# A change to a kernel

A Trainium2 kernel in Tile for eight cores. Each change is traced through the code before it is run; then its result is given, and at the end why.

## The inputs

From the reference program:

~~~python
D_MODEL = 1024
BATCH = 1
SEQ = 1024
DEPTH = 1
GDN_HEADS = 8
GDN_DK = 128
GDN_DV = 128
CONV_K = 4
CHUNK = 64
DSA_HEADS = 8
DSA_DH = 128
KV_RANK = 256
IDX_HEADS = 8
IDX_DIM = 64
TOPK_MAX = 256
Q_BLOCK = 128
NUM_BUCKETS = 32
MAX_DISTANCE = 128
EPS = 1e-6
GDN_W = GDN_HEADS * GDN_DV
DSA_W = DSA_HEADS * DSA_DH
SPLITS = (GDN_HEADS * GDN_DK, GDN_HEADS * GDN_DK, GDN_W,
          GDN_W, GDN_HEADS, GDN_HEADS,
          DSA_W, KV_RANK, DSA_W,
          IDX_HEADS * IDX_DIM, IDX_DIM, IDX_HEADS,
          2 * D_MODEL)
PROJ_W = sum(SPLITS)
kernel_name = 'hybrid_gdn_dsa_gated_merge_block'
_drawn_inputs = setup_float32
def setup_float32(seed: int = 0) -> dict:
    key = jax.random.key(0)
    ks = jax.random.split(key, 20)
    nrm = jax.random.normal
    D = D_MODEL
    x = nrm(ks[0], (BATCH, SEQ, D), jnp.float32)
    c = nrm(ks[1], (BATCH, D), jnp.float32)
    norm_g = 1.0 + 0.02 * nrm(ks[2], (DEPTH, D), jnp.float32)
    w_ada = nrm(ks[3], (DEPTH, D, 3 * D), jnp.float32) * D ** -0.5
    b_ada = 0.01 * nrm(ks[4], (DEPTH, 3 * D), jnp.float32)
    w_in = nrm(ks[5], (DEPTH, D, PROJ_W), jnp.float32) * D ** -0.5
    conv_w = nrm(ks[6], (DEPTH, CONV_K, 2 * GDN_HEADS * GDN_DK + GDN_W), jnp.float32) * CONV_K ** -0.5
    a_log = jnp.log(jax.random.uniform(ks[7], (DEPTH, GDN_HEADS), jnp.float32, 1.0, 16.0))
    dt = jnp.exp(jax.random.uniform(ks[8], (DEPTH, GDN_HEADS), jnp.float32,
                                    math.log(1e-3), math.log(1e-1)))
    dt_bias = jnp.log(jnp.expm1(dt))
    gdn_norm_g = 1.0 + 0.02 * nrm(ks[9], (DEPTH, GDN_DV), jnp.float32)
    w_o_gdn = nrm(ks[10], (DEPTH, GDN_W, D), jnp.float32) * GDN_W ** -0.5
    kv_norm_g = 1.0 + 0.02 * nrm(ks[11], (DEPTH, KV_RANK), jnp.float32)
    w_uk = nrm(ks[12], (DEPTH, KV_RANK, DSA_HEADS, DSA_DH), jnp.float32) * KV_RANK ** -0.5
    w_uv = nrm(ks[13], (DEPTH, KV_RANK, DSA_HEADS, DSA_DH), jnp.float32) * KV_RANK ** -0.5
    w_o_dsa = nrm(ks[14], (DEPTH, DSA_W, D), jnp.float32) * DSA_W ** -0.5
    w_out = nrm(ks[15], (DEPTH, D, D), jnp.float32) * D ** -0.5
    rel_bias = 0.5 * nrm(ks[16], (NUM_BUCKETS, DSA_HEADS), jnp.float32)
    final_g = 1.0 + 0.02 * nrm(ks[17], (D,), jnp.float32)
    return {'x': x, 'c': c, 'norm_g': norm_g, 'w_ada': w_ada, 'b_ada': b_ada, 'w_in': w_in,
            'conv_w': conv_w, 'a_log': a_log, 'dt_bias': dt_bias, 'gdn_norm_g': gdn_norm_g,
            'w_o_gdn': w_o_gdn, 'kv_norm_g': kv_norm_g, 'w_uk': w_uk, 'w_uv': w_uv,
            'w_o_dsa': w_o_dsa, 'w_out': w_out, 'rel_bias': rel_bias, 'final_g': final_g}
def setup_float32(seed=0):
    import zlib
    import numpy as np
    out = dict(_drawn_inputs(seed))
    spreads = {}
    factors = {'norm_g': 5.61,
     'b_ada': 6.559,
     'gdn_norm_g': 28.98,
     'kv_norm_g': 8.0,
     'rel_bias': 3.61,
     'final_g': 7.96}
    for name, (base, spread) in spreads.items():
        noise = np.random.default_rng([zlib.crc32(name.encode()), seed]).standard_normal(out[name].shape)
        drawn = base * np.exp(spread * noise) if base else spread * noise
        out[name] = __import__('jax').numpy.asarray(drawn.astype(out[name].dtype))
    for name, factor in factors.items():
        out[name] = (out[name] * factor).astype(out[name].dtype)
    return out
def setup_inputs():
    return {k: jnp.asarray(v).astype(jnp.bfloat16) for k, v in setup_float32(0).items()}
~~~

## The kernel

This version passes the check below. Parts that the changes do not touch are left out, as marked.

~~~python
import math
import numpy as np
import concourse.bass as bass
from concourse import mybir
dt = mybir.dt
F32, BF, HF = dt.float32, dt.bfloat16, dt.float16
ALU = mybir.AluOpType
ACTF = mybir.ActivationFunctionType
AX = mybir.AxisListType
GROUPS = [list(range(8))]
NEG = -1.0e30
EPS = 1e-6
N_BISECT = 12
def input_shard_spec():
    eight = ("core_a", "core_b", "hbm")
    return {
        "w_ada": (None, None, eight),
        "b_ada": (None, eight),
        "a_log": (None, eight),
        "dt_bias": (None, eight),
    }
def _bucket(n):
    n = max(n, 0)
    if n < 16:
        return n
    v = 16 + int(np.float32(np.log(np.float32(n) / np.float32(16.0))) / np.float32(math.log(8.0)) * np.float32(16))
    return min(v, 31)
def _consts():
    i = np.arange(128)
    ident = np.eye(128, dtype=np.float32)
    tri = (i[:, None] <= i[None, :]).astype(np.float32)
    c32 = np.concatenate([ident, tri], 1)
    lv = []
    for s in (1, 2, 4, 8, 16, 32, 64):
        j, k = i[:, None], i[None, :]
        m = ((j // (2 * s) == k // (2 * s)) & ((j // s) % 2 == 0) & ((k // s) % 2 == 1)).astype(np.float32)
        lv.append(m)
    lv = np.concatenate(lv, 1).astype(np.float16)
    oh = np.zeros((8, 32, 376), np.float32)
    for c in range(8):
        for u in range(376):
            n = 128 + 8 * 15 + c - u
            if n >= 0:
                oh[c, _bucket(n), u] = 1.0
    tpos = (8 * i[:, None] + np.arange(8)[None, :]).astype(np.float32)
    sel = np.zeros((8, 16, 2), np.float16)
    for c in range(8):
        sel[c, c, 0] = 1
        sel[c, 8 + c, 1] = 1
    e48 = (np.arange(48)[:, None] % 16 == np.arange(16)[None, :]).astype(np.float16)
    return c32, lv, oh.astype(np.float16), tpos, sel, e48
def kernel(tc, ins, outs):
    nc = tc.nc
    c32_np, lv_np, oh_np, tpos_np, sel_np, e48_np = _consts()
    c32_d = nc.inline_tensor(c32_np, name="kc32")
    lv_d = nc.inline_tensor(lv_np, name="klv")
    oh_d = nc.inline_tensor(oh_np, name="koh")
    tpos_d = nc.inline_tensor(tpos_np, name="ktpos")
    sel_d = nc.inline_tensor(sel_np, name="ksel")
    e48_d = nc.inline_tensor(e48_np, name="ke48")
    x = ins["x"][0]
    w_in = ins["w_in"][0]
    wink = w_in.rearrange("(k p) n -> p k n", p=128)
    import contextlib
    es = contextlib.ExitStack()
    with es:
        const = es.enter_context(tc.sbuf_pool(name="const", bufs=1))
        wp = es.enter_context(tc.sbuf_pool(name="wp", bufs=1))
        act = es.enter_context(tc.sbuf_pool(name="act", bufs=1))
        ar = es.enter_context(tc.sbuf_pool(name="ar", bufs=1))
        wk = es.enter_context(tc.sbuf_pool(name="wk", bufs=2))
        ps = es.enter_context(tc.psum_pool(name="ps", bufs=3))
        psw = es.enter_context(tc.psum_pool(name="psw", bufs=2))
        QO, UO, CO = 30720, 38912, 45088
        def mm(tag="d"):
            return ps.tile([128, 512], F32, name="mm" + tag, tag=tag)
        def mmh(tag="d"):
            return ps.tile([128, 1024], HF, name="mmh" + tag, tag=tag)
        def half():
            return psw.tile([128, 512], F32, name="w", tag="w")
        dma = nc.sync.dma_start
        pid = nc.sync.partition_id()
        adma = nc.scalar.dma_start
        wrm = const.tile([128, 1], F32, name="wrm")
        nc.vector.memset(wrm[:], 0.0)
        nc.scalar.activation(wrm[:], wrm[:], ACTF.Silu)
        vec = const.tile([8, 128], BF, name="vec")
        dma(out=vec[:], in_=ins["c"].rearrange("o (k p) -> (o k) p", p=128))
        c32 = const.tile([128, 256], F32, name="c32")
        dma(out=c32[:], in_=c32_d[:, :])
        ident = c32[:, 0:128]
        tri = c32[:, 128:256]
        wada = wp.tile([128, 8, 384], BF, name="wada", offset=0)
        wav = ins["w_ada"][0].rearrange("(k p) n -> p k n", p=128)
        dma(out=wada[:, 0:4], in_=wav[:, 0:4])
        xo = act.tile([128, 1024], BF, name="xo")
        dma(out=xo[:], in_=x.rearrange("(l r) d -> l r d", r=8)[:, bass.ds(pid, 1), :].rearrange("l r d -> l (r d)"))
        dma(out=wada[:, 4:8], in_=wav[:, 4:8])
        vec1 = const.tile([14, 128], BF, name="vec1")
        adma(out=vec1[8:11], in_=ins["b_ada"].rearrange("o (k p) -> (o k) p", p=128))
        adma(out=vec1[0:8], in_=ins["norm_g"].rearrange("o (k p) -> (o k) p", p=128))
        adma(out=vec1[11:13], in_=ins["kv_norm_g"].rearrange("o (k p) -> (o k) p", p=128))
        adma(out=vec1[13:14], in_=ins["gdn_norm_g"][:, :])
        gate0 = []
        gateh = []
        gate1 = []
        gate2 = []
        gate3 = []
        wkv = wp.tile([128, 8, 272], BF, name="wkv", offset=6144)
        dma(out=wkv[:, :, 0:256], in_=wink[:, :, 5136:5392])
        wg = wp.tile([128, 8, 8, 128], BF, name="wg", offset=20992)
        wgv = w_in[:, 0:4096].rearrange("(k p) (g h n) -> p k g h n", p=128, g=4, h=8)
        dma(out=wg[:, :, 1], in_=wgv[:, :, 1, bass.ds(pid, 1), :].rearrange("p k h n -> p k (h n)"))
        wki = wp.tile([128, 8, 2, 64], BF, name="wki", offset=10752)
        gate0.append(dma(out=wki[:, :, 0], in_=wink[:, :, 6928:6992]))
        gate0.append(dma(out=wkv[:, :, 256:272], in_=wink[:, :, 4096:4112]))
        alog = const.tile([128, 2], BF, name="alog")
        adma(out=alog[:, 0:1], in_=ins["a_log"][:, :].broadcast_to([128, 1]))
        adma(out=alog[:, 1:2], in_=ins["dt_bias"][:, :].broadcast_to([128, 1]))
        rb = const.tile([32, 2, 8], BF, name="rb")
        adma(out=rb[:, 0], in_=ins["rel_bias"][:, :])
        adma(out=rb[:, 1], in_=ins["rel_bias"][31:32, :].broadcast_to([32, 8]))
        tpos = const.tile([128, 1], F32, name="tpos")
        dma(out=tpos[:], in_=tpos_d[:, bass.ds(pid, 1)])
        sel = const.tile([16, 2], HF, name="sel")
        dma(out=sel[:], in_=sel_d[bass.ds(pid, 1), :, :].rearrange("o p n -> (o p) n"))
        oh = const.tile([32, 376], HF, name="oh")
        dma(out=oh[:], in_=oh_d[bass.ds(pid, 1), :, :].rearrange("o p n -> (o p) n"))
        vec2 = const.tile([12, 128], BF, name="vec2")
        conv_v = ins["conv_w"][0].rearrange("j (g h n) -> j g h n", g=3, h=8)
        for j in range(4):
            dma(out=vec2[3 * j:3 * j + 3],
                in_=conv_v[j, :, bass.ds(pid, 1), :].rearrange("g h n -> (g h) n"))
        gateh.append(dma(out=wg[:, :, 0], in_=wgv[:, :, 0, bass.ds(pid, 1), :].rearrange("p k h n -> p k (h n)")))
        wqi = wp.tile([128, 8, 512], BF, name="wqi", offset=12800)
        gate1.append(dma(out=wqi[:], in_=wink[:, :, 6416:6928]))
        wwi = wp.tile([128, 8, 8], BF, name="wwi")
        dma(out=wwi[:], in_=wink[:, :, 6992:7000])
        for g in (2,):
            (gate0 if g == 0 else gate3).append(dma(out=wg[:, :, g], in_=wgv[:, :, g, bass.ds(pid, 1), :].rearrange("p k h n -> p k (h n)")))
        e48 = const.tile([48, 16], HF, name="e48")
        dma(out=e48[:], in_=e48_d[:, :])
        lv = const.tile([128, 7, 128], HF, name="lv")
        dma(out=lv[:], in_=lv_d.rearrange("p (s n) -> p s n", s=7))
        late = gate2
        late.append(dma(out=wg[:, :, 4], in_=w_in[:, 4112:5136].rearrange("(k p) (h n) -> p k h n", p=128, h=8)[:, :, bass.ds(pid, 1), :].rearrange("p k h n -> p k (h n)")))
        wuk = wp.tile([128, 2, 128], BF, name="wuk", offset=57856)
        late.append(dma(out=wuk[:], in_=ins["w_uk"][0].rearrange("(t p) h d -> p t h d", p=128)[:, :, bass.ds(pid, 1), :].rearrange("p t h d -> p t (h d)")))
        late.append(dma(out=wg[:, :, 3], in_=wgv[:, :, 3, bass.ds(pid, 1), :].rearrange("p k h n -> p k (h n)")))
        late.append(dma(out=wg[:, :, 5], in_=w_in[:, 5392:6416].rearrange("(k p) (h n) -> p k h n", p=128, h=8)[:, :, bass.ds(pid, 1), :].rearrange("p k h n -> p k (h n)")))
        glv = w_in[:, 7000:9048].rearrange("(k p) (g h n) -> p k g h n", p=128, g=2, h=8)
        for g in range(2):
            late.append(dma(out=wg[:, :, 6 + g], in_=glv[:, :, g, bass.ds(pid, 1), :].rearrange("p k h n -> p k (h n)")))
        wuv = wp.tile([128, 2, 8, 128], BF, name="wuv", offset=53760)
        late.append(dma(out=wuv[:], in_=ins["w_uv"][0].rearrange("(t p) h d -> p t h d", p=128)))
        def wsq(n, o):
            v = ins[n][0].rearrange("(k p) n -> p k n", p=128)
            t = wp.tile([128, 8, 1024], BF, name=n, offset=o)
            for j in range(4):
                late.append(dma(out=t[:, 2 * j:2 * j + 2], in_=v[:, 2 * j:2 * j + 2]))
            return t
        wod = wsq("w_o_dsa", 0)
        wog = wsq("w_o_gdn", 37376)
        fg = const.tile([128, 1024], BF, name="fg")
        late.append(dma(out=fg[:], in_=ins["final_g"].rearrange("(o n) -> o n", o=1).broadcast_to([128, 1024])))
        wout = wsq("w_out", 20992)
        def gate(dmas, on):
            for d in dmas:
                tc.add_manual_dep(d.ins, on.ins.name, mybir.DependencyInfo(mybir.DependencyClass.Sync, mybir.DependencyReason.DATA), reason="hold for the exchange")
        mhalf = const.tile([128, 16], F32, name="mhalf")
        nc.gpsimd.memset(mhalf[:], -0.5)
        identh = const.tile([128, 128], HF, name="identh")
        nc.vector.tensor_copy(identh[:], ident)
        identb = const.tile([128, 128], BF, name="identb")
        nc.vector.tensor_copy(identb[:], ident)
        negm = const.tile([128, 128], BF, name="negm")
        nc.vector.tensor_scalar(negm[:], tri, -1.0, -NEG, ALU.add, ALU.mult)
        ones32 = const.tile([128, 128], F32, name="ones32")
        nc.gpsimd.memset(ones32[:], 1.0)
        ones1 = const.tile([128, 1], BF, name="ones1")
        nc.gpsimd.memset(ones1[:], 1.0)
        io8 = const.tile([128, 8], F32, name="io8")
        nc.gpsimd.iota(io8[:], pattern=[[1, 8]], base=0, channel_multiplier=0, allow_small_or_imprecise_dtypes=True)
        p2 = const.tile([128, N_BISECT + 1], F32, name="p2")
        for n in range(N_BISECT + 1):
            nc.gpsimd.memset(p2[:, n:n + 1], 0.5 ** n)
        esel = const.tile([128, 8, 8, 16], BF, name="esel")
        nc.gpsimd.tensor_copy(esel[:], identb[:].rearrange("p (b q) -> p b q", q=16).unsqueeze(2).broadcast_to([128, 8, 8, 16]))
        cols = const.tile([128, 34], F32, name="cols")
        pv = mmh()
        nc.tensor.transpose(pv[:, 0:8].bitcast(BF), vec[:], identb[0:8, 0:8])
        nc.vector.tensor_copy(cols[:, 0:8], pv[:, 0:8].bitcast(BF))
        sc = const.tile([128, 8], HF, name="sc")
        nc.scalar.activation(sc[:], cols[:, 0:8], ACTF.Silu)
        pv1 = mmh()
        nc.tensor.transpose(pv1[:, 0:14].bitcast(BF), vec1[:], identb[0:14, 0:14])
        nc.vector.tensor_copy(cols[:, 8:22], pv1[:, 0:14].bitcast(BF))
        def gather(dst, src, pat="R p f -> S p R f", rearr=False, stream=None, ns=None):
            with tc.collective(replica_groups=GROUPS, shared_outs=[dst], sems=1, stream=stream) as cc:
                (r,) = cc.sems
                kw = {"rearrange": pat} if rearr else {"repeat": pat}
                inc = cc.remote_dma_broadcast_einops(dst, src, remote_sem=r, **kw)
                cc.wait_inc(r, inc, acquire=[dst], expected_ns=ns)
        def rstd(out, ss, n, scale, eps):
            t = wk.tile([128, n], F32, name="rst%d" % n, tag="rst")
            nc.vector.tensor_scalar(t[:], ss, scale, eps, ALU.mult, ALU.add)
            nc.gpsimd.tensor_tensor(out, t[:], mhalf[:, 0:n], ALU.pow)
        junk = ar.tile([128, 1024], BF, name="junk", offset=QO)
        ssx = act.tile([128, 2], F32, name="ssx")
# ... lines 210 to 212 left out
        rx = act.tile([128, 1], F32, name="rx")
        rstd(rx[:], ssx[:, 0:1], 1, 1.0 / 1024, EPS)
        xr = wk.tile([128, 1024], F32, name="xr", tag="f4", bufs=2)
        nc.vector.tensor_scalar(xr[:], xo[:], rx[:], None, ALU.mult)
        xT = ar.tile([128, 1024], HF, name="xT", offset=QO + 2048)
# ... lines 218 to 226 left out
        hTa = ar.tile([128, 8, 1024], HF, name="hTa", offset=0)
        gather(hTa[:], xT[:], stream="h", ns=6500)
        pm = mm()
        for j in range(3):
            for k in range(8):
                nc.tensor.matmul(pm[:, j:j + 1], wada[:, k, 128 * j:128 * j + 128], sc[:, k:k + 1], start=(k == 0), stop=(k == 7))
        mod_own = const.tile([128, 3], F32, name="mod_own")
        mo = nc.vector.tensor_add(mod_own[:], pm[:, 0:3], cols[:, 16:19])
        gate(gate0, mo)
        mod = const.tile([128, 8, 3], F32, name="mod")
        gather(mod[:], mod_own[:], ns=1200)
        modf = mod[:].rearrange("p r j -> p (r j)")
        gg = const.tile([128, 8], F32, name="gg")
        nc.vector.scalar_tensor_tensor(gg[:], modf[:, 8:16], 1.0, cols[:, 8:16], ALU.add, ALU.mult)
        alf = act.tile([128, 2], F32, name="alf")
        nc.gpsimd.tensor_copy(alf[:], alog[:])
        ea = act.tile([128, 1], F32, name="ea")
        nc.scalar.activation(ea[:], alf[:, 0:1], ACTF.Exp)
        nc.scalar.activation(wrm[:], ea[:], ACTF.Silu)
        hT = act.tile([128, 8, 128], HF, name="hT")
# ... lines 247 to 253 left out
        gsm = const.tile([128, 8], HF, name="gsm")
        nc.gpsimd.tensor_scalar(gsm[:], modf[:, 16:24], 0.25, 0.0, ALU.mult, ALU.add)
        gd = nc.dram_tensor("gate_row", (1024,), HF)
        dma(out=gd.rearrange("(k p) -> p k", p=128), in_=gsm[:])
        gr = act.tile([128, 1024], HF, name="gr")
        late.append(dma(out=gr[:], in_=gd.rearrange("(o n) -> o n", o=1).broadcast_to([128, 1024])))
        nc.gpsimd.tensor_copy(wki[:, :, 1], wki[:, :, 0])
        kvo = act.tile([128, 512], HF, name="kvo")
# ... lines 262 to 272 left out
        ssc = act.tile([128, 1], F32, name="ssc")
        nc.scalar.activation(junk[:, 0:256], pc[:, 0:256], ACTF.Square, accum_out=ssc[:])
        rc = act.tile([128, 1], F32, name="rc")
        rstd(rc[:], ssc[:], 1, 1.0 / 256, EPS)
        ckn = act.tile([128, 256], F32, name="ckn")
# ... lines 278 to 284 left out
        kva = ar.tile([128, 8, 512], HF, name="kva", offset=16384)
        gather(kva[:], kvo[:], stream="kv", ns=3500)
        kvn = kva[:].rearrange("p r (s b q) -> p s b r q", s=4, b=8)
        ckN = act.tile([128, 2, 8, 128], HF, name="ckN")
        for t in range(2):
            nc.gpsimd.tensor_copy(ckN[:, t].rearrange("p b (r q) -> p b r q", r=8), kvn[:, t])
        kiN = act.tile([128, 8, 128], HF, name="kiN")
        nc.scalar.copy(kiN[:].rearrange("p b (r q) -> p b r q", r=8), kvn[:, 2])
        abN = act.tile([16, 8, 128], HF, name="abN")
# ... lines 294 to 297 left out
        for kt in (1, 3):
            v = hTa[:, :, 128 * kt:128 * kt + 128]
            nc.gpsimd.tensor_scalar(v, v, gg[:, kt:kt + 1], modf[:, kt:kt + 1], ALU.mult, ALU.add)
        with tc.issue_after(last.ins):
            for kt in (5, 6, 7):
                v = hTa[:, :, 128 * kt:128 * kt + 128]
# ... lines 304 to 307 left out
        rbd = const.tile([32, 8], HF, name="rbd")
        nc.vector.tensor_sub(rbd[:], rb[:, 0], rb[:, 1])
        rsel = ar.tile([32, 16 * 129], HF, name="rsel", offset=CO)
# ... lines 311 to 317 left out
        bias = const.tile([128, 256], HF, name="bias")
        nc.vector.tensor_copy(bias[:].rearrange("p (a r q) -> p a r q", a=2, r=8), pb[:, 0:256].rearrange("p (a q r) -> p a r q", a=2, r=8))
        dg = ar.tile([128, 12, 128], HF, name="dg", offset=CO + 4224)
        for i in range(12):
            nc.gpsimd.tensor_scalar(dg[:, i], identh[:], cols[:, 22 + i:23 + i], 0.0, ALU.mult, ALU.add)
        up = ar.tile([128, 3, 1028], HF, name="up", offset=UO)
        nc.gpsimd.memset(up[:, :, 0:4], 0.0)
        qkv = ar.tile([128, 4, 1024], HF, name="qkv", offset=QO)
        lastm = [None]
        def proj(g, hf, tag="d"):
            p = mm(tag)
            for k in range(8):
                m = nc.tensor.matmul(p[:].rearrange("p (r n) -> p r n", r=4), wg[:, k, g], hTa[:, 4 * hf:4 * hf + 4, 128 * k:128 * k + 128], start=(k == 0), stop=(k == 7))
            lastm[0] = m
            return p
        with tc.issue_after(lkv.ins):
            for g in (1, 0):
                upv = up[:, g, 4:1028].rearrange("p (b q r) -> p r b q", b=8, r=8)
# ... lines 336 to 342 left out
        with tc.issue_after(lastq.ins):
            qiT = act.tile([128, 4, 128], HF, name="qiT")
# ... lines 345 to 352 left out
            wis = act.tile([128, 8], F32, name="wis")
            nc.vector.tensor_copy(wis[:], pwi[:, 0:8])
            wab = act.tile([128, 8], F32, name="wab")
            nc.vector.tensor_scalar(wab[:], wis[:], -1.0, None, ALU.mult)
            nc.vector.tensor_max(wab[:], wab[:], wis[:])
            wsg = act.tile([128, 8], F32, name="wsg")
            nc.vector.tensor_scalar(wsg[:], wis[:], 0.0, None, ALU.is_ge)
            nc.vector.tensor_scalar(wsg[:], wsg[:], 2.0, -1.0, ALU.mult, ALU.add)
            dsg = act.tile([128, 8, 128], HF, name="dsg")
            for h in range(8):
                nc.gpsimd.tensor_scalar(dsg[:, h], identh[:], wsg[:, h:h + 1], 0.0, ALU.mult, ALU.add)
            kidx = wk.tile([128, 1024], F32, name="kidx", tag="f4", bufs=2)
            nc.gpsimd.iota(kidx[:].rearrange("p (b r q) -> p b r q", b=8, r=8), pattern=[[128, 8], [1, 8], [8, 16]], base=0, channel_multiplier=0, allow_small_or_imprecise_dtypes=True)
            cmask = const.tile([128, 1024], BF, name="cmask")
            nc.vector.tensor_scalar(cmask[:], kidx[:], tpos[:], -NEG, ALU.is_gt, ALU.mult)
        sps = [half(), half()]
        for hf in range(2):
            for h in range(0, 8, 2):
# ... lines 371 to 374 left out
                for j in range(2):
                    rl = wk.tile([128, 512], HF, name="rl", tag="rl", bufs=3)
# ... lines 377 to 381 left out
        rmx = act.tile([128, 1], F32, name="rmx")
        rmn = act.tile([128, 1], F32, name="rmn")
        rm2 = act.tile([128, 4], F32, name="rm2")
# ... lines 385 to 389 left out
        tsb = wk.tile([128, 1024], F32, name="tsb", tag="f4", bufs=2)
# ... lines 391 to 394 left out
        dcol = act.tile([128, N_BISECT + 1], F32, name="dcol")
        ncol = act.tile([128, N_BISECT + 1], F32, name="ncol")
        rng = act.tile([128, 1], F32, name="rng")
# ... lines 398 to 400 left out
        mid = act.tile([128, 1], F32, name="mid")
        nc.vector.tensor_copy(mid[:], dcol[:, 1:2])
        cnt = act.tile([128, 1], F32, name="cnt")
        stp = act.tile([128, 1], F32, name="stp")
        jc = act.tile([128, 1024], dt.uint8, name="jc")
# ... lines 406 to 410 left out
        usb = wk.tile([128, 1024], F32, name="usb", tag="f4", bufs=2)
# ... lines 412 to 415 left out
        m8 = act.tile([128, 8], F32, name="m8")
        nc.vector.max(m8[:], usb[:])
        j8 = act.tile([128, 8], F32, name="j8")
        thr = act.tile([128, 1], F32, name="thr")
        nc.vector.scalar_tensor_tensor(j8[:], io8[:], cnt[:], m8[:], ALU.is_equal, ALU.mult, accum_out=thr[:])
        mb = act.tile([128, 1024], BF, name="mb")
# ... lines 422 to 434 left out
        zz = act.tile([128, 2, 8], F32, name="zz")
        nc.vector.tensor_scalar(zz[:, 0], pabv[:, 0], alf[:, 1:2], None, ALU.add)
        nc.vector.tensor_scalar(zz[:, 1], pabv[:, 1], -1.0, None, ALU.mult)
        za = act.tile([128, 2, 8], F32, name="za")
        nc.vector.scalar_tensor_tensor(za[:], zz[:], -1.0, zz[:], ALU.mult, ALU.max)
        nc.scalar.activation(za[:], za[:], ACTF.Tanh, scale=0.5)
        epst = const.tile([128, 1], F32, name="epst")
        nc.gpsimd.memset(epst[:], EPS)
        halft = const.tile([128, 1], F32, name="halft")
        nc.gpsimd.memset(halft[:], 0.5)
        sq = ar.tile([128, 2, 1024], BF, name="sq", offset=CO + 8192)
# ... lines 446 to 457 left out
        with tc.issue_after(lsil.ins):
            nc.scalar.activation(za[:], za[:], ACTF.Ln, scale=0.5, bias=halft[:])
            sp = act.tile([128, 2, 8], F32, name="sp")
# ... lines 461 to 464 left out
            dd = act.tile([128, 2, 8], F32, name="dd")
            nc.vector.tensor_scalar(dd[:].rearrange("p a b -> p (a b)"), pdc[:, 0:16], ea[:], -1.0, ALU.mult, ALU.mult)
            ds = act.tile([128, 8], F32, name="ds")
            nc.gpsimd.tensor_tensor(ds[:], dd[:, 0], sp[:, 1], ALU.subtract)
            lss = act.tile([128, 2, 8], F32, name="lss")
            nc.scalar.activation(lss[:].rearrange("p a b -> p (a b)"), pss[:, 0:16], ACTF.Ln, bias=epst[:])
            gp = nc.gpsimd
            hk = act.tile([128, 8], F32, name="hk")
            lcat = act.tile([128, 3, 8], F32, name="lcat")
            lk = act.tile([128, 8], F32, name="lk")
# ... lines 475 to 479 left out
            l3 = act.tile([128, 3, 16], BF, name="l3")
            lr = act.tile([128, 2, 16], F32, name="lr")
# ... lines 482 to 490 left out
            lT = act.tile([48, 128], BF, name="lT")
            nc.scalar.copy(lT[:], plt[0:48, 0:128].bitcast(BF))
            ecat = act.tile([128, 4, 8], F32, name="ecat")
            nc.scalar.activation(ecat[:, 0:3], lcat[:, 0:3], ACTF.Exp)
            nc.scalar.activation(ecat[:, 3], dd[:, 1], ACTF.Exp)
            beta = act.tile([128, 8], F32, name="beta")
            nc.scalar.activation(beta[:], sp[:, 1], ACTF.Exp, scale=-1.0)
        Yf = ar.tile([128, 8, 128], HF, name="Yf", offset=CO)
        atT = ar.tile([128, 8, 128], HF, name="atT", offset=CO + 2048)
        id4 = identh[:].unsqueeze(1).broadcast_to([128, 4, 128])
        def expo(which, hf, tag):
            pe = mm(tag)
            for b4 in range(4):
                b = 4 * hf + b4
                o = pe[:, 128 * b4:128 * b4 + 128]
                nc.tensor.matmul(o, e48[:, 8 * which + b:8 * which + b + 1].broadcast_to([48, 128]), lT[:], start=True, stop=False)
                nc.tensor.matmul(o, identb[:], negm[:], start=False, stop=True)
            e = wk.tile([128, 512], F32, name="eE", tag="eE", bufs=3)
            for b4 in range(4):
                b = 4 * hf + b4
                nc.scalar.activation(e[:, 128 * b4:128 * b4 + 128], pe[:, 128 * b4:128 * b4 + 128], ACTF.Exp, bias=lk[:, b:b + 1])
            return e
        bX, bY, bB = [None, None], [None, None], [None, None]
        for hf in range(2):
# ... lines 515 to 519 left out
            B = wk.tile([128, 4, 128], HF, name="B", tag="B", bufs=2)
            nc.vector.tensor_mul(B[:].rearrange("p a b -> p (a b)"), pkk[:], e[:])
            bB[hf] = B
            B0 = wk.tile([128, 4, 128], HF, name="B0", tag="B0", bufs=2)
# ... lines 524 to 527 left out
            X = wk.tile([128, 4, 128], HF, name="X", tag="X", bufs=4)
            nc.vector.tensor_sub(X[:], id4, p1[:].rearrange("p (a b) -> p a b", a=4))
            Y = wk.tile([128, 4, 128], HF, name="Y", tag="Y", bufs=4)
            nc.gpsimd.tensor_sub(Y[:], id4, B0[:])
            bX[hf], bY[hf] = X, Y
        vb = ar.tile([128, 8, 128], HF, name="vb", offset=CO + 4096)
        kbe = ar.tile([128, 8, 128], HF, name="kbe", offset=CO + 6144)
        kd = ar.tile([128, 8, 128], HF, name="kd", offset=CO + 8192)
        for s in range(1, 7):
            for hf in range(2):
                X, Y = bX[hf], bY[hf]
                Bs = wk.tile([128, 4, 128], HF, name="Bs", tag="Bs", bufs=5)
# ... lines 540 to 543 left out
                M1 = wk.tile([128, 4, 128], HF, name="M1", tag="M1", bufs=2)
# ... lines 545 to 550 left out
                if s < 6:
# ... lines 552 to 555 left out
                    Xn = wk.tile([128, 4, 128], HF, name="X", tag="X", bufs=4)
                    nc.vector.tensor_add(Xn[:].rearrange("p a b -> p (a b)"), X[:].rearrange("p a b -> p (a b)"), pX[:])
                    Yn = wk.tile([128, 4, 128], HF, name="Y", tag="Y", bufs=4)
# ... lines 559 to 582 left out
        nWT = ar.tile([128, 8, 128], HF, name="nWT", offset=CO + 10240)
        for hf in range(2):
            pw = mm("g")
            for b4 in range(4):
                b = 4 * hf + b4
                nc.tensor.matmul(pw[:, 128 * b4:128 * b4 + 128], kbe[:, b], Yf[:, b], start=True, stop=True)
            nc.scalar.activation(nWT[:, 4 * hf:4 * hf + 4].rearrange("p a b -> p (a b)"), pw[:], ACTF.Copy, scale=-1.0)
        og = ar.tile([128, 8, 128], F32, name="og", offset=UO)
        ro = act.tile([128, 8], F32, name="ro")
        on = ar.tile([128, 8, 128], HF, name="on", offset=CO + 6144)
        oas = ar.tile([128, 8, 128], BF, name="oas", offset=UO + 4096)
        jg = act.tile([128, 128], BF, name="jg")
        oss = act.tile([128, 8], F32, name="oss")
        S16 = None
        S32 = None
        for b in range(8):
            pvn = mm("g")
            nc.tensor.matmul(pvn[:, 0:128], Yf[:, b], vb[:, b], start=True, stop=(b == 0))
            if b > 0:
                nc.tensor.matmul(pvn[:, 0:128], nWT[:, b], S16[:], start=False, stop=True)
            vn = wk.tile([128, 128], HF, name="vn", tag="vn")
            nc.scalar.copy(vn[:], pvn[:, 0:128])
            po = mm("g")
            nc.tensor.matmul(po[:, 0:128], atT[:, b], vn[:], start=True, stop=True)
            if b > 0:
                nc.tensor.matmul(po[:, 128:256], qkv[:, 0, 128 * b:128 * b + 128], S16[:], start=True, stop=True)
                o1 = wk.tile([128, 128], F32, name="o1", tag="o1")
                nc.scalar.activation(o1[:], po[:, 128:256], ACTF.Copy, scale=ecat[:, 1, b:b + 1])
                nc.vector.tensor_add(og[:, b], o1[:], po[:, 0:128])
            else:
                nc.vector.tensor_copy(og[:, b], po[:, 0:128])
            nc.scalar.activation(jg[:], og[:, b], ACTF.Square, accum_out=oss[:, b:b + 1])
            if b < 7:
                pS = mm("g")
                nc.tensor.matmul(pS[:, 0:128], kd[:, b], vn[:], start=True, stop=True)
                n16 = wk.tile([128, 128], HF, name="S16", tag="S16")
                n32 = wk.tile([128, 128], F32, name="S32", tag="S32")
                if b == 0:
                    nc.vector.tensor_copy(n16[:], pS[:, 0:128])
                    nc.vector.tensor_copy(n32[:], pS[:, 0:128])
                else:
                    nc.vector.scalar_tensor_tensor(n16[:], S32[:], ecat[:, 3, b:b + 1], pS[:, 0:128], ALU.mult, ALU.add)
                    nc.vector.scalar_tensor_tensor(n32[:], S32[:], ecat[:, 3, b:b + 1], pS[:, 0:128], ALU.mult, ALU.add)
                S16, S32 = n16, n32
        pend = tc.cur_priority
        wukT = act.tile([128, 2, 128], BF, name="wukT")
        pu = mmh()
        for t in range(2):
            nc.tensor.transpose(pu[:, 128 * t:128 * t + 128].bitcast(BF), wuk[:, t], identb[:])
        nc.vector.tensor_copy(wukT[:].rearrange("p t n -> p (t n)"), pu[:, 0:256].bitcast(BF))
        qbT = ar.tile([128, 1024], HF, name="qbT", offset=24576)
        for hf in range(2):
            p = proj(4, hf)
            nc.scalar.activation(qbT[:, 512 * hf:512 * hf + 512], p[:], ACTF.Copy, scale=128.0 ** -0.5)
        qls = ar.tile([128, 8, 2, 128], HF, name="qls", offset=16384)
        for t in range(2):
            for hf in range(2):
                p = mm()
                nc.tensor.matmul(p[:], wukT[:, t], qbT[:, 512 * hf:512 * hf + 512], start=True, stop=True)
                nc.any.tensor_copy(qls[:, 4 * hf:4 * hf + 4, t], p[:].rearrange("p (r n) -> p r n", r=4))
        qlr = act.tile([128, 8, 2, 128], HF, name="qlr")
        gather(qlr[:].rearrange("p h t n -> p h (t n)"), qls[:].rearrange("p h t n -> p h (t n)"), "R p S f -> S p R f", True, stream="q", ns=2300)
        qlT = act.tile([128, 2, 8, 8, 16], HF, name="qlT")
        for t in range(2):
            nc.gpsimd.tensor_copy(qlT[:, t].rearrange("p b h q -> p h b q"), qlr[:, :, t].rearrange("p h (b q) -> p h b q", b=8))
        for hf in range(2):
            p = proj(3, hf)
            th = wk.tile([128, 512], HF, name="th", tag="rl", bufs=3)
            nc.scalar.activation(th[:], p[:], ACTF.Tanh, scale=0.5)
            nc.vector.scalar_tensor_tensor(qkv[:, 3, 512 * hf:512 * hf + 512], th[:], 1.0, p[:], ALU.add, ALU.mult)
        zgs = ar.tile([128, 8, 384], HF, name="zgs", offset=24576)
        for hf in range(2):
            p = proj(5, hf)
            th = wk.tile([128, 512], HF, name="th", tag="rl", bufs=3)
            nc.scalar.activation(th[:], p[:], ACTF.Tanh, scale=0.5)
            nc.vector.scalar_tensor_tensor(zgs[:, 4 * hf:4 * hf + 4, 0:128], th[:].rearrange("p (r n) -> p r n", r=4), 1.0, p[:].rearrange("p (r n) -> p r n", r=4), ALU.add, ALU.mult)
        for r2 in range(4):
            p = mm()
            for j in range(2):
                for k in range(8):
                    nc.tensor.matmul(p[:, 256 * j:256 * j + 256].rearrange("p (g n) -> p g n", g=2), hTa[:, 2 * r2 + j, 128 * k:128 * k + 128], wg[:, k, 6:8], start=(k == 0), stop=(k == 7))
            nc.scalar.activation(zgs[:, 2 * r2:2 * r2 + 2, 128:384], p[:].rearrange("p (r n) -> p r n", r=2), ACTF.Tanh, scale=0.5)
        zgr = act.tile([128, 8, 384], HF, name="zgr")
        gather(zgr[:], zgs[:], "R p S f -> S p R f", True, stream="z", ns=3000)
        hp2 = tc.high_priority(offset=tc.cur_priority - pend)
        hp2.__enter__()
        for h4 in range(2):
            c4 = slice(4 * h4, 4 * h4 + 4)
            rstd(ro[:, c4], oss[:, c4], 4, 1.0 / 128, EPS)
            nc.vector.tensor_mul(on[:, c4], og[:, c4], ro[:, c4].unsqueeze(2).broadcast_to([128, 4, 128]))
            poT = mmh("g")
            for b4 in range(4):
                nc.tensor.transpose(poT[:, 128 * b4:128 * b4 + 128], on[:, 4 * h4 + b4], identh[:])
            nc.vector.scalar_tensor_tensor(
                oas[:].rearrange("p r (b q) -> p r b q", b=8)[:, :, c4],
                poT[:, 0:512].rearrange("p (b q r) -> p r b q", b=4, r=8), cols[:, 21:22],
                qkv[:, 3].rearrange("p (r b q) -> p r b q", r=8, b=8)[:, :, c4], ALU.mult, ALU.mult)
        oaT = act.tile([128, 8, 128], BF, name="oaT")
        gather(oaT[:], oas[:], "R p S f -> S p R f", True, stream="o", ns=1500)
        hp2.__exit__(None, None, None)
        ckt = ar.tile([128, 8, 2, 128], HF, name="ckt", offset=12288)
        for t in range(2):
            p = mmh()
            for b in range(8):
                nc.tensor.transpose(p[:, 128 * b:128 * b + 128], ckN[:, t, b], identh[:])
            nc.any.tensor_copy(ckt[:, :, t], p[:].rearrange("p (b n) -> p b n", b=8))
        olT = ar.tile([128, 2, 8, 8, 16], HF, name="olT", offset=0)
        for b in (0, 1, 2, 3, 7, 6, 5, 4):
            n = 128 * (b + 1)
            Ls = []
            for c0 in range(0, b + 1, 4):
                c1 = min(c0 + 4, b + 1)
                L = mm("g") if b in (6, 4) else half()
                o = L[:, 0:128 * (c1 - c0)]
                for t in range(2):
                    nc.tensor.matmul(o, qlT[:, t, b].rearrange("p h q -> p (h q)"), ckN[:, t, c0:c1].rearrange("p b n -> p (b n)"), start=(t == 0), stop=False)
                for kb in range(max(c0, b - 1), c1):
                    bo = 128 if kb == b else 0
                    nc.tensor.matmul(L[:, 128 * (kb - c0):128 * (kb - c0) + 128], identh[:], bias[:, bo:bo + 128], start=False, stop=False)
                nc.tensor.matmul(o, esel[:, b].rearrange("p h q -> p (h q)"), mb[:, 128 * c0:128 * c1], start=False, stop=True)
                Ls.append((o, 128 * c0, 128 * c1))
            nmx = wk.tile([128, 3], F32, name="nmx", tag="nmx")
            for i, (o, a0, a1) in enumerate(Ls):
                nc.vector.tensor_reduce(nmx[:, i:i + 1], o, AX.X, ALU.max, negate=True)
            nm = nmx[:, 0:1]
            if len(Ls) == 2:
                nc.vector.tensor_tensor(nmx[:, 2:3], nmx[:, 0:1], nmx[:, 1:2], ALU.min)
                nm = nmx[:, 2:3]
            P = ar.tile([128, 1024], HF, name="P", offset=4096, bufs=2)
            sm = wk.tile([128, 2], F32, name="sm", tag="sm")
            for i, (o, a0, a1) in enumerate(Ls):
                nc.scalar.activation(P[:, a0:a1], o, ACTF.Exp, bias=nm, accum_out=sm[:, i:i + 1])
            if len(Ls) == 2:
                nc.vector.tensor_add(sm[:, 0:1], sm[:, 0:1], sm[:, 1:2])
            nc.vector.reciprocal(sm[:, 0:1], sm[:, 0:1])
            nc.vector.tensor_scalar(P[:, 0:n], P[:, 0:n], sm[:, 0:1], None, ALU.mult)
            pp = mmh()
            for kb in range(b + 1):
                nc.tensor.transpose(pp[:, 128 * kb:128 * kb + 128], P[:, 128 * kb:128 * kb + 128], identh[:])
            PT = ar.tile([128, 1024], HF, name="PT", offset=8192, bufs=2)
            nc.any.tensor_copy(PT[:, 0:n], pp[:, 0:n])
            po = mm()
            for t in range(2):
                for kb in range(b + 1):
                    nc.tensor.matmul(po[:, 128 * t:128 * t + 128], ckt[:, kb, t], PT[:, 128 * kb:128 * kb + 128], start=(kb == 0), stop=(kb == b))
            nc.any.tensor_copy(olT[:, :, b].rearrange("p t h q -> p t (h q)"), po[:, 0:256].rearrange("p (t n) -> p t n", t=2))
        mbv = ar.tile([128, 1024], BF, name="mbv", offset=QO)
        mga = ar.tile([128, 1024], BF, name="mga", offset=QO + 2048)
        for i in range(2):
            sl = slice(512 * i, 512 * i + 512)
            p = mm("g")
            for h in range(8):
                nc.tensor.matmul(p[:], oaT[:, h], wog[:, h, sl], start=(h == 0), stop=(h == 7))
            nc.vector.scalar_tensor_tensor(mga[:, sl].rearrange("p (h n) -> p h n", h=4), zgr[:, 4 * i:4 * i + 4, 128:256], 1.0, p[:].rearrange("p (h n) -> p h n", h=4), ALU.add, ALU.mult)
        obg = ar.tile([128, 8, 128], BF, name="obg", offset=UO)
        for hh in range(2):
            p = mm()
            for h4 in range(4):
                h = 4 * hh + h4
                for t in range(2):
                    nc.tensor.matmul(p[:, 128 * h4:128 * h4 + 128].rearrange("p (b q) -> p b q", q=16), wuv[:, t, h], olT[:, t, :, h, :], start=(t == 0), stop=(t == 1))
            nc.vector.tensor_mul(obg[:, 4 * hh:4 * hh + 4], p[:].rearrange("p (a b) -> p a b", a=4), zgr[:, 4 * hh:4 * hh + 4, 0:128])
        for i in range(2):
            sl = slice(512 * i, 512 * i + 512)
            p = mm()
            for h in range(8):
                nc.tensor.matmul(p[:], obg[:, h], wod[:, h, sl], start=(h == 0), stop=(h == 7))
            nc.vector.scalar_tensor_tensor(mbv[:, sl].rearrange("p (h n) -> p h n", h=4), zgr[:, 4 * i:4 * i + 4, 256:384], 1.0, p[:].rearrange("p (h n) -> p h n", h=4), ALU.add, ALU.mult)
        mT = ar.tile([128, 8, 128], BF, name="mT", offset=CO)
        for i in range(2):
            p = mm("g")
            for k4 in range(4):
                k = 4 * i + k4
                o = p[:, 128 * k4:128 * k4 + 128]
                nc.tensor.matmul(o, mbv[:, 128 * k:128 * k + 128], identb[:], start=True, stop=False)
                nc.tensor.matmul(o, mga[:, 128 * k:128 * k + 128], identb[:], start=False, stop=True)
            if i == 0:
                nc.vector.tensor_copy(mT[:, 0:4].rearrange("p a b -> p (a b)"), p[:])
            else:
                nc.scalar.copy(mT[:, 4:8].rearrange("p a b -> p (a b)"), p[:])
        y = ar.tile([128, 1024], F32, name="y", offset=CO + 2048)
        yf = ar.tile([128, 1024], F32, name="yf", offset=CO + 6144)
        junk2 = ar.tile([128, 1024], BF, name="junk2", offset=QO)
        ssy = act.tile([128, 2], F32, name="ssy")
        for i in range(2):
            sl = slice(512 * i, 512 * i + 512)
            p = mm()
            for k in range(8):
                nc.tensor.matmul(p[:], mT[:, k], wout[:, k, sl], start=(k == 0), stop=(k == 7))
            nc.vector.tensor_mul(y[:, sl], p[:], gr[:, sl])
            nc.vector.tensor_add(y[:, sl], y[:, sl], xo[:, sl])
            nc.scalar.activation(junk2[:, sl], y[:, sl], ACTF.Square, accum_out=ssy[:, i:i + 1])
            nc.vector.tensor_mul(yf[:, sl], y[:, sl], fg[:, sl])
        sst = act.tile([128, 1], F32, name="sst")
        nc.vector.tensor_add(sst[:], ssy[:, 0:1], ssy[:, 1:2])
        ry = act.tile([128, 1], F32, name="ry")
        rstd(ry[:], sst[:], 1, 1.0 / 1024, EPS)
        yo = ar.tile([128, 1024], BF, name="yo", offset=CO + 10240)
        nc.vector.tensor_scalar(yo[:, 0:512], yf[:, 0:512], ry[:], None, ALU.mult)
        nc.scalar.activation(yo[:, 512:1024], yf[:, 512:1024], ACTF.Copy, scale=ry[:])
        fin = wp.tile([128, 8, 1024], BF, name="fin", offset=0)
        gather(fin[:], yo[:])
        nc.sync.dma_start(out=outs[0][0].rearrange("(l r) d -> l r d", r=8), in_=fin[:])
~~~

## The check

Each version is built for the chip and then run in the instruction-level simulator with its race detector on. The run must end, and the outputs must be finite and agree with the reference within bounds. A version can fail by a data race, a semaphore race, a deadlock, NaN or inf, wrong values, a read of memory that it has not written, or a refusal by the build. The simulator fills memory that was never written with NaN and refuses most reads of bytes that still belong to an earlier tile. Tile gives a tile its slot at its first write; tiles of one tag take their slots in the order in which the code first writes them, while other ready work may be reordered; a deadlock over slots is found when the kernel is built. The race detector takes semaphore waits and drains, with what follows from them, as order. Queue order serves between TensorE's matmuls and transposes, except in the row-tile case below; on another engine it does not order a compute instruction's write after an earlier compute instruction's read, whatever the distance. It also counts as data races, when nothing orders them, two engines on one PSUM bank and 32-partition quadrant, reads included; two matmuls from different row tiles of one tiling mode into one bank and quadrant; and two Pool instructions in which different Q7 cores both read or both write the same 16 partitions, the cores being counted from each operand's start partition. A wait on an engine's compute instruction covers its earlier compute instructions. Most reads of SBUF or PSUM bytes last written under another tensor's name are refused, padding included.

## Change 1, to the kernel above

~~~diff
--- before.py
+++ after.py
@@ -2,6 +2,7 @@
 import numpy as np
 import concourse.bass as bass
 from concourse import mybir
+from concourse.libnrt import PhysicalAddress, get_dma_mask_from_physical, logical_to_physical_core_id
 dt = mybir.dt
 F32, BF, HF = dt.float32, dt.bfloat16, dt.float16
 ALU = mybir.AluOpType
@@ -781,5 +782,18 @@
         nc.vector.tensor_scalar(yo[:, 0:512], yf[:, 0:512], ry[:], None, ALU.mult)
         nc.scalar.activation(yo[:, 512:1024], yf[:, 512:1024], ACTF.Copy, scale=ry[:])
         fin = wp.tile([128, 8, 1024], BF, name="fin", offset=0)
-        gather(fin[:], yo[:])
-        nc.sync.dma_start(out=outs[0][0].rearrange("(l r) d -> l r d", r=8), in_=fin[:])
+        def route(src, node):
+            dst = logical_to_physical_core_id(src - src % 8, node, trn_type="TRN2")
+            own = logical_to_physical_core_id(src, node, trn_type="TRN2")
+            return PhysicalAddress.from_phys(dst), get_dma_mask_from_physical(own, dst)
+        with tc.collective(replica_groups=GROUPS, shared_outs=[fin[:]], sems=1) as cc:
+            for arm in tc.SwitchCoreId([mybir.EngineType.Pool]):
+                r = arm.logical % 8
+                to, mask = route(arm.logical, arm.node_id_4)
+                cc.remote_dma(fin[:, r], yo[:], remote_sem=cc.sems[0], pid=to.pnc, routing_id=to.rid, dma_engine_mask=mask)
+                if r == 0:
+                    inc = sum(bin(route(arm.logical + j, arm.node_id_4)[1]).count("1") for j in range(8))
+                    cc.wait_inc(cc.sems[0], inc, acquire=[fin[:]])
+        for arm in tc.SwitchCoreId([mybir.EngineType.SP]):
+            if arm.logical % 8 == 0:
+                nc.sync.dma_start(out=outs[0][0].rearrange("(l r) d -> l r d", r=8), in_=fin[:])
~~~

### Trace

1. The hunks, in order.
 - Import hunk: adds `PhysicalAddress`, `get_dma_mask_from_physical` and `logical_to_physical_core_id`. No buffer is touched.
 - Final hunk, removed part: `gather(fin[:], yo[:])`, in which every core sends to every core and waits, and the unconditional SP store into `outs[0][0]`.
 - Final hunk, helper: `route(src, node)` computes the physical address of the group's first core and an engine mask.
 - Final hunk, collective: one semaphore `cc.sems[0]` and shared output `fin` `[128, 8, 1024]` BF. A Pool switch over core ids issues one `remote_dma` per core into `fin[:, r]`, and `wait_inc` only where `r == 0`.
 - Final hunk, store: an SP switch whose store exists only for `arm.logical % 8 == 0`.

2. Does the destination indexing cover `fin` exactly once on core 0?
 - The source is `yo[:]`, `[128, 1024]` BF, 2048 bytes per partition. The destination `fin[:, r]` is `[128, 1024]` BF, so the shapes and dtypes agree.
 - Core 0 writes bytes 0..2047 of the tile, core 3 writes 6144..8191, and core 7 writes 14336..16383. The slices are disjoint and fill the 16384 bytes.
 - Row order: `xo` was loaded from `(l r) d -> l r d` at `r = pid`, so partition l of core r holds sequence row 8l + r.
 - The store uses the same `(l r) d -> l r d` view with `fin[l, r]`. Core 3, partition 5 lands in row 43, as it should. The values on core 0 are placed correctly.

3. Does `route` send to the right core?
 - For src 0: `src - src % 8` = 0, own = dst, a local transfer.
 - For src 3: dst is logical 0. For src 7: also 0. If logical ids run past 8, src 11 gives 8, the first of its own eight.
 - `pid=to.pnc` and `routing_id=to.rid` both come from `PhysicalAddress.from_phys(dst)`. The destination is consistent for all eight arms.
 - The Trainium skill does not say how these helpers behave, so acceptance of the keyword names stays open.

4. Does the awaited count match the increments?
 - The core 0 arm sums the ones in `route(arm.logical + j, ...)[1]` for j = 0..7. Each is the mask that sender j itself computes with the same function and node, as sender 3 does with `route(3, node)`.
 - All eight senders name `cc.sems[0]` as `remote_sem` on core 0. If each selected engine posts one increment, the sum is every increment.
 - The Trainium skill (DMA: Bandwidth & Descriptors) states that only the full count means the data has landed, and warns that a partial count says nothing about which bytes have. The wait here is for a sum over all senders, so it cannot pass with one sender missing, provided each engine in a mask posts once. How `remote_dma` counts is not printed.

5. Can a later or earlier use of the semaphore meet this wait?
 - `sems=1` gives this collective one semaphore, and no other wait in the block names it. On cores 1..7 nobody posts to it and nobody waits on it.
 - No collective follows this one. No second meaning for an increment is visible.

6. Can a sender write `fin` before core 0 has finished with the old bytes at offset 0?
 - `fin` has `offset=0` in `wp` and overlays `wod`, which is 8 * 1024 * 2 = 16384 bytes, exactly the same range. `wada`, `wkv`, `wki` and part of `wqi` lay there earlier.
 - The last `wod` reads are the matmuls into `p` before `mbv`. They feed `mT`, then `y`, then core 0's `yo`.
 - Another core may be faster than core 0, so its own `yo` proves nothing about core 0. The protection is `shared_outs=[fin[:]]` with `replica_groups=GROUPS`, the same declaration that `gather` makes; Tile makes ready signals for a collective and its peers wait for them.
 - Whether those waits precede the sends inside the switch arms is builder work that is not printed. No printed line omits the declaration.

7. Is core 0's store ordered behind the arrivals?
 - `cc.wait_inc(..., acquire=[fin[:]])` is on Pool and names `fin`. The store on SP reads `in_=fin[:]` in a later switch, and Tile generates the Pool-to-SP wait from that access.
 - On core 0 both arms are the taken ones. On cores 1..7 the SP arm contains nothing that needs the data, so no core waits for data that is not sent to it.

8. Is `yo` complete before it is sent?
 - `yo[:, 0:512]` is written on VectorE and `yo[:, 512:1024]` on ScalarE. `remote_dma` reads `yo[:]`, and Tile tracks both writers.
 - `yo` is not overwritten afterwards, so the source cannot change under an outstanding send.
 - Known hardware hazard: the Trainium skill (Debugging Trainium Hangs) warns of crossbar transposes beside remote writes. The printed transposes here are TensorE ones and no printed DMA passes `transpose=True`, so that hazard is closed as far as the lines show.

9. Who now writes `outs[0]` on each core?
 - Before: the store was unconditional, and each of the eight cores held all of `fin`. Every instance of `outs[0]` received 1024 rows.
 - After, arm 0: `0 % 8 == 0`, the store is issued, and all 1024 rows are written.
 - After, arm 3: `3 % 8 == 3`, nothing is issued. Arm 7: nothing.
 - No other line of the printed kernel writes `outs[0]`, so cores 1..7 finish with that tensor untouched.

10. Is `outs[0]` one tensor shared by the eight, or one per core?
 - The old code had eight cores write the whole range with no order between their stores. Shared DRAM would have made those stores unordered writes to one place, and that version passes.
 - Each core therefore likely has its own output. On seven of them it is never written, and the simulator fills unwritten memory with NaN.
 - `input_shard_spec` describes inputs only. No printed line declares that the output lives on core 0 alone.
 - The remaining question is whether the comparison looks past core 0. The stated requirement is that the outputs be finite and agree. If all eight are examined, seven are NaN. If only the first is taken, step 2 shows it to be right. The code does not settle this.

11. Does the missing wait on cores 1..7 create a read of unwritten `fin`? Its only reader is the store in arm 0. No device instruction there touches those bytes, so no read fault arises inside the kernel. The unwritten data would show only in the output tensors.

12. Weighing.
 - The core 0 path is sound on the printed lines: disjoint slices, matching masks, an acquiring wait, then the store.
 - The certain fact on every schedule is that seven output tensors receive nothing. It becomes a failure if the finiteness check covers them, and it would then appear as NaN.
 - Behind it rank the unprinted behaviours: the acceptance and counting of `remote_dma` in a switch arm, which could give a refusal or a hang.
 - The forecast is NaN in the outputs of the cores other than 0, with substantial doubt because the comparison may take core 0 alone.

Verdict before the run: it produces NaN or inf (chance of passing: 42 in 100).

### Result

The version passed the check.

## Why change 1 passed

A near version read memory that it had not written, or went out of bounds:

~~~text
concourse.bass_interp.WorkerFailure: Worker process crashed during simulation: 2 (exit code 1), 4 (exit code 1), 6 (exit code 1), 7 (exit code 1), 8 (exit code 1)
Worker 2 raised RuntimeError: Attempt to read data for sbuf tensor fin_2038 (id: 285) accessed memory that's potentially conflicting with
- w_o_dsa_177 (line 159, id: 27)
(The other workers' errors are in this exception's `raised`, and on stderr.)
~~~

From that version to this one:

~~~diff
--- before.py
+++ after.py
@@ -795,3 +795,5 @@
                     inc = sum(bin(route(arm.logical + j, arm.node_id_4)[1]).count("1") for j in range(8))
                     cc.wait_inc(cc.sems[0], inc, acquire=[fin[:]])
-        nc.sync.dma_start(out=outs[0][0].rearrange("(l r) d -> l r d", r=8), in_=fin[:])
+        for arm in tc.SwitchCoreId([mybir.EngineType.SP]):
+            if arm.logical % 8 == 0:
+                nc.sync.dma_start(out=outs[0][0].rearrange("(l r) d -> l r d", r=8), in_=fin[:])
~~~

The easiest place to break is the read of `fin` after a gather that fills only one core. Only the `r == 0` arm declares `cc.wait_inc(cc.sems[0], inc, acquire=[fin[:]])`, and every `remote_dma` targets the group's first core. On cores 1 to 7 nobody writes `fin`, whose bytes at `offset=0` last belonged to `wod`, allocated under the name `w_o_dsa`. The near version kept the store unconditional, so those cores read `in_=fin[:]`. Its message names exactly that pair: `fin_2038` against `w_o_dsa_177`. The guard `if arm.logical % 8 == 0:` around the SP store removes that read everywhere except where the data arrives.

On core 0 the eight slices `fin[:, r]`, r = 0..7, cover the tile, and `inc` sums the ones of the same masks that the senders use. A settled fact is that `wait_inc` executes nothing by default: the later read of `fin`, named in `acquire=`, waits on SP for the count. Because that read comes after the join, it waits for the largest total over the arms, which is core 0's `inc`. Seven output tensors stay unwritten, and the pass shows that this is not counted against the version; that the result is taken from core 0 alone is likely, not printed. The pass settles nothing about the chip.

The trace in hindsight. Step 12 went wrong. Step 10 inferred one output per core from the old unconditional stores, and it left open which of them are compared: "The code does not settle this." Step 12 nevertheless forecast NaN, as if all eight were checked for finiteness. A deliberate `if arm.logical % 8 == 0:` on the store, together with sends routed only to `src - src % 8`, pointed to a result collected on the first core. The printed code could suggest this, but it could not prove which outputs are compared.

Step 7 placed the wait on Pool and had Tile make a Pool-to-SP wait. By the settled facts `wait_inc` holds no engine; the SP read of `fin` itself waits for the count, and after the join it takes the largest total over the arms. Step 5 was false in saying that on cores 1 to 7 nobody posts to the semaphore and nobody waits on it: the join pads the lower totals up to core 0's, and the end of the kernel waits for every announced count.

Step 11 was right that no reader of `fin` remains on cores 1 to 7, which is the real risk of this edit, but it gave it four sentences and did not name `w_o_dsa` as the earlier owner there. Step 6 had named that overlay.

To carry over. When an all-core gather becomes a send to one core, check that every read of the received tile is confined to the core where it arrives; an output left unwritten on the other cores is a fault only if those outputs are compared.
